# A change to a kernel

A Trainium2 kernel in Tile for eight cores. Each change is traced through the code before it is run; then its result is given, and at the end why.

## The inputs

From the reference program:

~~~python
D_MODEL = 1024
BATCH = 1
SEQ = 256
DEPTH = 2
CHUNK = 64
MEM_LEN = 256
QBLOCK = 128
EPS = 1e-6
DIFF_HEADS = 4
DIFF_DK = 64
DIFF_DV = 2 * DIFF_DK
DIFF_SCALE = DIFF_DK ** -0.5
MLA_HEADS = 4
MLA_NOPE = 128
MLA_ROPE = 64
MLA_DV = 128
MLA_Q_LORA = 256
MLA_KV_LORA = 128
MLA_SCALE = (MLA_NOPE + MLA_ROPE) ** -0.5
ROPE_BASE = 10000.0
EVEN_SPLITS = (DIFF_HEADS * 2 * DIFF_DK, DIFF_HEADS * 2 * DIFF_DK, DIFF_HEADS * DIFF_DV, MLA_Q_LORA, MLA_KV_LORA, MLA_ROPE)
EVEN_IN = sum(EVEN_SPLITS)
EVEN_MIX = DIFF_HEADS * DIFF_DV + MLA_HEADS * MLA_DV
SB_HEADS = 16
SB_DH = 64
SB_WIDTH = SB_HEADS * SB_DH
SB_SCALE = SB_DH ** -0.5
XA_HEADS = 4
XA_DH = D_MODEL // XA_HEADS
D_FF = 4 * D_MODEL
N_EVEN = (DEPTH + 1) // 2
N_ODD = DEPTH // 2
kernel_name = 'chunk_causal_hybrid_diff_mla_stickbreak'
_drawn_inputs = setup_float32
def setup_float32(seed: int = 0) -> dict:
    key = jax.random.key(0)
    ks = iter(jax.random.split(key, 40))
    def nrm(shape, scale):
        return jax.random.normal(next(ks), shape, jnp.float32) * scale
    def gain(shape):
        return 1.0 + nrm(shape, 0.02)
    L, E, O, D = DEPTH, N_EVEN, N_ODD, D_MODEL
    return {
        'x': nrm((BATCH, SEQ, D), 1.0),
        'mem': nrm((BATCH, MEM_LEN, D), 1.0),
        'ev_norm': gain((E, D)),
        'ev_w_in': nrm((E, D, EVEN_IN), D ** -0.5),
        'diff_lq1': nrm((E, DIFF_DK), 0.1),
        'diff_lk1': nrm((E, DIFF_DK), 0.1),
        'diff_lq2': nrm((E, DIFF_DK), 0.1),
        'diff_lk2': nrm((E, DIFF_DK), 0.1),
        'diff_subln': gain((E, DIFF_DV)),
        'mla_g_cq': gain((E, MLA_Q_LORA)),
        'mla_w_uq': nrm((E, MLA_Q_LORA, MLA_HEADS * (MLA_NOPE + MLA_ROPE)), MLA_Q_LORA ** -0.5),
        'mla_g_ckv': gain((E, MLA_KV_LORA)),
        'mla_w_ukv': nrm((E, MLA_KV_LORA, MLA_HEADS * (MLA_NOPE + MLA_DV)), MLA_KV_LORA ** -0.5),
        'ev_w_out': nrm((E, EVEN_MIX, D), EVEN_MIX ** -0.5),
        'od_norm': gain((O, D)),
        'sb_w_in': nrm((O, D, 3 * SB_WIDTH), D ** -0.5),
        'sb_w_out': nrm((O, SB_WIDTH, D), SB_WIDTH ** -0.5),
        'xa_norm': gain((L, D)),
        'xa_mem_norm': gain((L, D)),
        'xa_wq': nrm((L, D, D), D ** -0.5),
        'xa_wkv': nrm((L, D, 2 * D), D ** -0.5),
        'xa_wo': nrm((L, D, D), D ** -0.5),
        'mlp_norm': gain((L, D)),
        'mlp_w1': nrm((L, D, D_FF), D ** -0.5),
        'mlp_w2': nrm((L, D_FF, D), D_FF ** -0.5),
        'final_norm': gain((D,)),
    }
def setup_float32(seed=0):
    import zlib
    import numpy as np
    out = dict(_drawn_inputs(seed))
    spreads = {}
    factors = {'ev_norm': 2.723,
     'diff_lk1': 3.028,
     'diff_lq2': 3.193,
     'diff_subln': 4.658,
     'mla_g_cq': 8.0,
     'mla_g_ckv': 8.0,
     'od_norm': 6.231,
     'xa_norm': 8.0,
     'xa_mem_norm': 8.0,
     'final_norm': 2.793}
    for name, (base, spread) in spreads.items():
        noise = np.random.default_rng([zlib.crc32(name.encode()), seed]).standard_normal(out[name].shape)
        drawn = base * np.exp(spread * noise) if base else spread * noise
        out[name] = __import__('jax').numpy.asarray(drawn.astype(out[name].dtype))
    for name, factor in factors.items():
        out[name] = (out[name] * factor).astype(out[name].dtype)
    return out
def setup_inputs():
    return {k: jnp.asarray(v).astype(jnp.bfloat16) for k, v in setup_float32(0).items()}
~~~

## The kernel

This version passes the check below. Parts that the changes do not touch are left out, as marked.

~~~python
import math
import numpy as np
from concourse import bass, mybir
BF = mybir.dt.bfloat16
F32 = mybir.dt.float32
F32R = mybir.dt.float32r
F16 = mybir.dt.float16
AF = mybir.ActivationFunctionType
OP = mybir.AluOpType
AX = mybir.AxisListType
GROUPS = [list(range(8))]
EPS = 1e-6
NEG = -1e30
C8 = ("core_a", "core_b", "hbm")
C4 = ("core_a", "core_b")
def input_shard_spec():
    return {
        "mla_w_uq": (None, None, C4),
        "mla_w_ukv": (None, None, C4),
        "ev_w_out": (None, None, C8),
        "sb_w_out": (None, None, C8),
        "xa_wq": (None, None, C4),
# ... lines 23 to 30 left out
def _consts():
    i = np.arange(128)
    ident = np.eye(128)
    ntri = -(i[:, None] > i[None, :]).astype(np.float64)
    nones = -np.ones((128, 128))
    mstick = np.where(i[:, None] >= i[None, :], NEG, 0.0)
    zeros = np.zeros((128, 128))
    shared = np.concatenate([ident, ntri, nones, mstick, zeros, mstick], axis=1)
    inv = 10000.0 ** (-np.arange(32, dtype=np.float64) / 32)
    ang = np.arange(256)[None, :] * inv[:, None]
# ... lines 41 to 44 left out
    for r in range(8):
# ... lines 46 to 50 left out
        per[r, :, 256:512] = np.where(mask, 0.0, NEG)
    bft = mybir.dt.np(BF) if hasattr(mybir.dt, "np") else None
    return shared, rope, per, bft
def kernel(tc, ins, outs):
# ... lines 55 to 65 left out
    with ExitStack() as es:
# ... lines 67 to 71 left out
        def W(shape, name, dt=BF, tag=None):
            return wp.tile(shape, dt, name=name, tag=tag or name)
        def PS(shape, dt=F32, tag="ps"):
            t = pp.tile([128, 512 if dt == F32 else 1024], dt, name=tag, tag=tag, bufs=6 if tag == "ps" else 2)
            n = int(np.prod(shape[1:]))
            v = t[0 : shape[0], 0:n]
            if len(shape) == 3:
                v = v.rearrange("p (a b) -> p a b", a=shape[1])
            return v
        def T(shape, name, dt=BF):
            nb = int(np.prod(shape[1:])) * (4 if dt in (F32, F32R) else 2)
            for lim, n in ((64, 16), (512, 8), (1024, 12), (1536, 6), (2048, 4), (4096, 1)):
                if nb <= lim:
                    break
            return sb.tile([shape[0], *shape[1:]], dt, name=name, tag=f"t{lim}", bufs=n)
        dma = nc.sync.dma_start
        act, dve, pe, pool = nc.scalar, nc.vector, nc.tensor, nc.gpsimd
        def mm(o, lhsT, rhs, start, stop):
            pe.matmul(o, lhsT=lhsT, rhs=rhs, start=start, stop=stop)
        ET = mybir.EngineType
# ... lines 92 to 95 left out
        def dma(out, in_):
            i = nc.sync.dma_start(out=out, in_=in_)
            if gate[0] is not None:
                tc.add_manual_dep(i.ins, gate[0], mybir.DependencyInfo(mybir.DependencyClass.Sync, mybir.DependencyReason.DATA), reason="paced load")
            return i
        def mm(o, lhsT, rhs, start, stop):
            gate[1] = pe.matmul(o, lhsT=lhsT, rhs=rhs, start=start, stop=stop)
        def pace():
            gate[0] = gate[1].ins.name
# ... lines 105 to 111 left out
        act.dma_start(out=evr[:], in_=ins["ev_norm"][0].rearrange("(k p) -> k p", p=128))
        ident = cid[:]
        wkr2 = W([128, 8, 128], "wkr2", tag="s2a")
        xg = W([128, 8, 2, 256], "xg", F16, tag="s8a")
# ... lines 116 to 138 left out
        lq = W([1, 4, 64], "lq")
        for i, n in enumerate(["diff_lq1", "diff_lq2", "diff_lk1", "diff_lk2"]):
            dma(out=lq[:, i, :], in_=ins[n][:, :])
        memn = W([128, 2, 1024], "memn")
# ... lines 143 to 153 left out
        def load_rows(ap2d, n):
            nonlocal r0
            dma(out=rows[r0 : r0 + n, :], in_=ap2d)
            r0 += n
            return r0 - n
# ... lines 159 to 168 left out
        L = [dict(), dict()]
        def alloc_l(l):
            d = L[l]
            d["wqx"] = W([128, 8, 256], f"wqx{l}", tag=["wqx0", "s4b"][l])
            d["wox"] = W([128, 8, 128], f"wox{l}")
            d["w1"] = W([128, 8, 512], f"w1{l}")
            d["w2"] = W([128, 4, 1024], f"w2{l}", tag=["w20", "s8a"][l])
        def load_kv(l):
            d = L[l]
            d["wvx"] = W([128, 8, 128], f"wvx{l}", tag="wvx")
            d["wkx"] = W([128, 8, 256], f"wkx{l}", tag="wkx")
            dma(out=d["wvx"][:], in_=ins["xa_wkv"][l][:, bass.ds(pid * 128 + 1024, 128)].rearrange(kpf, p=128))
            dma(out=d["wkx"][:], in_=ins["xa_wkv"][l][:, bass.ds((pid // 2) * 256, 256)].rearrange(kpf, p=128))
        def load_x(l):
            dma(out=L[l]["wqx"][:], in_=ins["xa_wq"][l].rearrange(kpf, p=128))
            dma(out=L[l]["wox"][:], in_=ins["xa_wo"][l].rearrange(kpf, p=128))
        def load_w1(l, k):
            dma(out=L[l]["w1"][:, 4 * k : 4 * k + 4], in_=ins["mlp_w1"][l, 512 * k : 512 * k + 512].rearrange(kpf, p=128))
        def load_w2(l, k):
            dma(out=L[l]["w2"][:, 2 * k : 2 * k + 2], in_=ins["mlp_w2"][l, 256 * k : 256 * k + 256].rearrange(kpf, p=128))
        def load_sbw(i):
            sbw.append(W([128, 8, 128], f"sbw{i}", tag=["wk", "wq", "wv"][i]))
            dma(out=sbw[i][:], in_=ins["sb_w_in"][0, :, bass.ds(pid * 128 + 1024 * i, 128)].rearrange(kpf, p=128))
# ... lines 192 to 212 left out
        def warm(n):
            p = PS([128, 512])
            for i in range(n):
                mm(p, wz[:, 0:128], wz[:], True, True)
        warm(5)
        def rstd_from(o, sums, D, tmp, power=-0.5, bias_t=None, n=128):
            act.activation(out=tmp, in_=sums, func=AF.Ln, scale=1.0 / D, bias=epst[0:n, :])
            if bias_t is None:
                act.activation(out=o, in_=tmp, func=AF.Exp, scale=power)
            else:
                act.activation(out=o, in_=tmp, func=AF.Exp, scale=power, bias=bias_t[0:n, :])
        def acc(o, pairs, stop=True):
            n = len(pairs)
            for i, (l, r) in enumerate(pairs):
                mm(o, l, r, i == 0, stop and i == n - 1)
        def acc_on(dl, pairs):
            for i, (a, b) in enumerate(pairs):
                mm(dl, a, b, False, i == len(pairs) - 1)
        def proj(o, w, sl, rhs):
            acc(o, [(w[:, k, sl], rhs[:, k, :]) for k in range(8)])
        def ev(eng, out, in_, g=None):
            if eng == "a":
                if g is None:
                    act.copy(out=out, in_=in_)
                else:
                    act.activation(out=out, in_=in_, func=AF.Copy, scale=g)
            elif g is None:
                dve.tensor_copy(out=out, in_=in_)
            else:
                dve.tensor_scalar(out=out, in0=in_, scalar1=g, scalar2=None, op0=OP.mult)
        def split_hi(hi, src, g=None):
            ev("a", hi, src, g)
        def split_lo(lo, hi, src, g=None):
            if g is None:
                dve.tensor_tensor(out=lo, in0=src, in1=hi, op=OP.subtract)
            else:
                dve.scalar_tensor_tensor(out=lo, in0=src, scalar=g, in1=hi, op0=OP.mult, op1=OP.subtract)
        def split(hi, lo, src, g=None):
            split_hi(hi, src, g)
            split_lo(lo, hi, src, g)
        HL = ((0, 0), (0, 1), (1, 0))
        def proj2(o, w, sl, rhs):
            acc(o, [(w[:, k, sl], rhs[:, k, h]) for k in range(8) for h in range(2)])
        def sq_act(src, ss, t, jk):
            act.activation(out=jk[:, t], in_=src[:, t], func=AF.Square, accum_out=ss[:, t : t + 1])
        def sq_dve(src, ss, t, jk):
            dve.scalar_tensor_tensor(out=jk[:, t], in0=src[:, t], scalar=1.0, in1=src[:, t], op0=OP.mult, op1=OP.mult, accum_out=ss[:, t : t + 1])
        full = slice(0, 128)
        xss = W([128, 2], "xss", F32)
        xrs = W([128, 2], "xrs", F32)
# ... lines 263 to 268 left out
        for t in range(2):
            for b in range(4):
                for kk in range(2):
                    k = b + 4 * kk
                    pe.transpose(ptr[b][:, kk, t * 128 : t * 128 + 128], xn[:, t, k * 128 : k * 128 + 128], ident)
            if t == 0:
                pe.transpose(pg_, evr[:, :], ident[0:8, 0:8])
                act.copy(out=gev[:], in_=pg_)
        identh = W([128, 128], "identh", F16)
        pool.tensor_copy(out=identh[:], in_=ident)
        dup = W([128, 128], "dup")
        for a in range(2):
            pool.tensor_copy(out=dup[:, 64 * a : 64 * a + 64], in_=ident[:, 0:64])
        for a in range(2):
            pool.tensor_tensor(out=dup[:, 64 * a : 64 * a + 64], in0=dup[:, 64 * a : 64 * a + 64], in1=ident[:, 64:128], op=OP.add)
        xbc = W([128, 256], "xbc", F32)
        pckv, pkr, pdk = PS([128, 256]), PS([128, 256]), PS([128, 256])
        def step(p, w, sl, k):
            for h in range(2):
                mm(p, w[:, k, sl], xg[:, k, h], k == 0 and h == 0, k == 7 and h == 1)
        for k in range(8):
            split(xg[:, k, 0], xg[:, k, 1], ptr[k % 4][:, k // 4], gev[:, k : k + 1])
            if k == 1:
                pool.tensor_copy(out=wkr2[:, :, 0:64], in_=wkr[:, :, 0:64])
                pool.tensor_copy(out=wkr2[:, :, 64:96], in_=wkr[:, :, 32:64])
                pool.tensor_copy(out=wkr2[:, :, 96:128], in_=wkr[:, :, 0:32])
            if k == 3:
                pool.tensor_copy(out=xgo[:, 0:4], in_=xg[:, 0:4, :, bass.ds(half, 128)])
            step(pckv, wc, full, k)
            if k >= 4:
# ... lines 299 to 301 left out
        for t in range(2):
            rb = T([128, 128], "rb", F32)
            act.activation(out=rb[:], in_=onef[:], func=AF.Copy, scale=xrs[:, t : t + 1])
            rbs.append(rb)
        pool.tensor_copy(out=xgo[:, 4:8], in_=xg[:, 4:8, :, bass.ds(half, 128)])
        pbx = PS([128, 256])
        for t in range(2):
# ... lines 309 to 328 left out
        p = PS([128, 4], BF)
        pe.transpose(p, rowse[:, :], ident[0:4, 0:4])
        pb = PS([128, 256])
        mm(pb, oner[:], sq[:], True, True)
# ... lines 333 to 370 left out
        wqr2 = W([128, 2, 128], "wqr2")
        pool.tensor_copy(out=wqr2[:, :, 0:64], in_=wuq[:, :, 128:192])
        pool.tensor_copy(out=wqr2[:, :, 64:96], in_=wuq[:, :, 160:192])
        pool.tensor_copy(out=wqr2[:, :, 96:128], in_=wuq[:, :, 128:160])
        rbm = []
        for t in range(2):
            rb = T([128, 128], "rb", F32)
            pool.tensor_scalar(out=rb[:], in0=onef[:], scalar1=mrs[:, t : t + 1], scalar2=None, op0=OP.mult)
            rbm.append(rb)
        pcq = [PS([128, 128]) for _ in range(2)]
        for c in range(2):
            proj2(pcq[c], wcq, slice(c * 128, c * 128 + 128), xgo)
        cqT = W([128, 2, 2, 128], "cqT", F16)
        sqq = T([128, 2, 128], "sqq", F32R)
        pk2 = PS([128, 256])
        acc(pk2, [(dup, kch[:, 0]), (dup, kch[:, 1])])
        pkn = PS([128, 256])
        acc(pkn, [(wukv[:, 0:128], ckvn[:, h]) for h in range(2)])
        prow = PS([128, 22], BF, "pm")
        pe.transpose(prow, rows[:, :], ident[0:22, 0:22])
        Sd = []
        for h in range(2):
            hs = slice(h * 64, h * 64 + 64)
            Sh = PS([128, 256])
            acc(Sh, [(ident, bias[:, 0:256])] + [(qT[hs, a], kT[hs, b]) for a, b in HL])
            Sd.append(Sh)
        pdv = [PS([128, 128], tag="pm")]
        def dv_mm(t, i0, i1):
            for i in range(i0, i1):
                mm(pdv[t], xg[:, i // 2, i % 2, t * 128 : t * 128 + 128], wv[:, i // 2, :], i == 0, i == 15)
# ... lines 401 to 416 left out
        def softmax_max(S, name, scale=None):
            st = T([128, 4], name + "st", F32)
            dve.tensor_reduce(out=st[:, 0:1], in_=S, axis=AX.X, op=OP.max, negate=True)
            if scale is not None:
                dve.tensor_tensor(out=st[:, 3:4], in0=st[:, 0:1], in1=scale, op=OP.mult)
            return st
        def softmax_exp(S, st, name, scale=None):
            P = T([128, 256], name + "P", F32R)
            if scale is None:
                act.activation(out=P[:], in_=S, func=AF.Exp, bias=st[:, 0:1], accum_out=st[:, 1:2])
            else:
                act.activation(out=P[:], in_=S, func=AF.Exp, bias=st[:, 3:4], scale=scale, accum_out=st[:, 1:2])
            return P
        def recip(st):
            dve.reciprocal(out=st[:, 2:3], in_=st[:, 1:2])
            return st[:, 2:3]
        def diag(r, by=None):
            o = T([128, 128], "dg", F32R)
            if by is None:
                dve.tensor_scalar(out=o[:], in0=identf, scalar1=r, scalar2=None, op0=OP.mult)
            else:
                dve.tensor_scalar(out=o[:], in0=identf, scalar1=r, scalar2=by, op0=OP.mult, op1=OP.mult)
            return o
        def tr_P(o, pairs, eng):
            for e, t in eng:
                p = PS([128, 128])
                acc(p, [(P[:, t * 128 : t * 128 + 128], dg[:]) for P, dg in pairs])
                ev(e, o[:, t], p)
        pqn = PS([128, 128])
        acc(pqn, [(wuq[:, c, 0:128], cqT[:, c, h]) for c in range(2) for h in range(2)])
        pqr = PS([128, 128])
        acc(pqr, [(wqr2[:, c, :], cqT[:, c, h]) for c in range(2) for h in range(2)])
        mem_bc = W([128, 256], "mbc", F32)
        pmb = PS([128, 256], tag="pm")
        for t in range(2):
            mm(pmb[:, t * 128 : t * 128 + 128], rbm[t][:], identf, True, True)
        pmisc = PS([128, 3])
        acc(pmisc[:, 0:2], [(sqq[:, c], oner[:, 0:2]) for c in range(2)])
        mm(pmisc[:, 2:3], onef[0:1, :], ls[:, 3:4], True, True)
        qrf = W([128, 128], "qrf", F32)
# ... lines 457 to 466 left out
        S = PS([128, 256])
        acc(S, [(ident, bias[:, 256:512])] + [(qn[:, a], knT[:, b]) for a, b in HL] + [(qr[:, a], krd[:, b]) for a, b in HL])
        rcq = W([128, 4], "rcq", F32)
        nlam = W([128, 1], "nlam", F32)
# ... lines 471 to 479 left out
        for t in range(2):
            acc(pvm[:, t], [(ckvn[:, h, t * 128 : t * 128 + 128], wukv[:, 128:256]) for h in range(2)])
        dv_mm(0, 10, 16)
        pdv.append(PS([128, 128]))
# ... lines 484 to 496 left out
        def mem_tr(b):
            pmt[b] = PS([128, 2, 256], BF)
            for kk in range(2):
                k = b + 4 * kk
                for t in range(2):
                    pe.transpose(pmt[b][:, kk, t * 128 : t * 128 + 128], memn[:, t, k * 128 : k * 128 + 128], ident)
        mT = W([128, 8, 2, 256], "mT0", F16, tag="mT")
        g_of = lambda l, k: gT[:, g_mem + 8 * l + k : g_mem + 8 * l + k + 1]
# ... lines 505 to 511 left out
        osend = W([128, 3, 128], "osend", F16)
        acc(pod, [(vd[:, h, t], pT[:, t]) for t in range(2) for h in range(2)])
        sqo = T([128, 128], "sqo", F32R)
        act.activation(out=sqo[:], in_=pod, func=AF.Square)
        acc(po, [(vm[:, h, t], pTm[:, t]) for t in range(2) for h in range(2)])
        mem_tr(1)
        dl = [PS([128, 128], tag="pm") for _ in range(2)]
        for t in range(2):
            mm(dl[t], xc[:, t], ident, True, False)
        mm(pb, oner[:], sqo[:], True, True)
        lno = T([128, 128], "lno", F32)
# ... lines 523 to 525 left out
        podg = T([128, 128], "podg", F32)
        ev("d", podg[:], pod, gs[:])
        split(mT[:, 1, 0], mT[:, 1, 1], pmt[1][:, 0], g_of(0, 1))
        rstd_from(rbo[:], pb, 128, lno[:])
        dve.tensor_tensor(out=osend[:, 0], in0=podg[:], in1=rbo[:], op=OP.mult)
        class Exchange:
            def __init__(self, outs_, stream=None):
                self.es = ExitStack()
                self.cc = self.es.enter_context(tc.collective(replica_groups=GROUPS, shared_outs=outs_, sems=len(outs_), stream=stream))
                self.n = 0
            def send(self, sends):
                cc, at = self.cc, self.n
                incs = [cc.remote_dma_broadcast_einops(s[0], s[1], remote_sem=cc.sems[at + i], **{s[3]: s[2]}) for i, s in enumerate(sends)]
                for i, s in enumerate(sends):
                    cc.wait_inc(cc.sems[at + i], incs[i], acquire=[s[0]])
                self.n += len(sends)
            def close(self):
                self.es.close()
        AG = ("R p f -> S p R f", "repeat")
        A2A = ("R p S f -> S p R f", "rearrange")
        def gtile(name, dt=F16):
            return gp.tile([128, 8, 256], dt, name=name, tag="ag", bufs=1)
        def htile(name, dt=F16):
            return gp.tile([128, 8, 128], dt, name=name, tag="ah", bufs=12)
        def flat(ap):
            return ap.rearrange("p a b -> p (a b)")
        def stat_buf(n=256):
            return rp.tile([8, n], F32R, name="sg", tag=f"sg{n}", bufs=3)
        def x_bufs(n):
            return [htile(f"hx{h}") for h in range(n)], stat_buf()
        def h_bufs():
            return [htile(f"hT{t}") for t in range(2)], stat_buf()
        def aps(bufs):
            return [b[:] for b in bufs[0]] + [bufs[1][:]]
        def v_bufs(l):
            L[l]["vt"] = [htile(f"vt{l}{t}") for t in range(2)]
            return [v[:] for v in L[l]["vt"]]
# ... lines 563 to 566 left out
        hb0 = h_bufs()
        ex = Exchange([ogs[c][:] for c in (1, 2, 0)] + aps(xb) + vb + [p[:] for p in pgs] + aps(hb0))
        ex.send([(ogs[c][:], osend[:, c]) + AG for c in (1, 2, 0)])
        def mem_g(l, k):
            g = gT[:, g_mem + 8 * l + k : g_mem + 8 * l + k + 1]
            ev("ad"[k % 2], mT[:, k], pmt[k % 4][:, k // 4], g)
        def mem_g2(k):
            split(mT[:, k, 0], mT[:, k, 1], pmt[k % 4][:, k // 4], gT[:, g_mem + k : g_mem + k + 1])
        def v_mm(l):
            d = L[l]
            if l:
                d["pv"] = PS([128, 256])
                proj(d["pv"], d["wvx"], full, mT)
            else:
                d["pv"] = [PS([128, 128]) for _ in range(2)]
                for t in range(2):
                    acc(d["pv"][t], [(d["wvx"][:, k, :], mT[:, k, 0, t * 128 : t * 128 + 128]) for k in range(8)])
        def v_done(l, ex):
            d = L[l]
            vs = W([128, 256], f"vs{l}", F16)
            if l:
                dve.tensor_tensor(out=vs[:], in0=d["pv"], in1=mem_bc[:], op=OP.mult)
            for t in range(2):
                sl = slice(t * 128, t * 128 + 128)
                if l == 0:
                    dve.tensor_tensor(out=vs[:, sl], in0=d["pv"][t], in1=mem_bc[:, sl], op=OP.mult)
                ex.send([(d["vt"][t][:], vs[:, sl]) + AG])
        def k_mm(l, c):
            d = L[l]
            if c == 0 and l:
                d["KT"] = W([128, 2, 2 - l, 256], f"KT{l}", F16)
                d["pk"] = {}
            d["pk"][c] = PS([128, 256])
            (proj if l else proj2)(d["pk"][c], d["wkx"], slice(c * 128, c * 128 + 128), mT)
        def k_done(l, c, mid=None):
            d = L[l]
            if l:
                dve.tensor_tensor(out=d["KT"][:, c, 0], in0=d["pk"][c], in1=mem_bc[:], op=OP.mult)
            else:
                kf = T([128, 256], "kxf", F32)
                dve.tensor_tensor(out=kf[:], in0=d["pk"][c], in1=mem_bc[:], op=OP.mult)
                split_hi(d["KT"][:, c, 0], kf[:])
                if mid:
                    mid()
                split_lo(d["KT"][:, c, 1], d["KT"][:, c, 0], kf[:])
        def vw_mm(l, i):
            d = L[l]
            if i == 0:
                d["VW"] = W([128, 4, 2, 128], f"VW{l}", F16)
                d["pw"] = {}
            p = d["pw"][i] = PS([128, 2, 128])
            for q in range(2):
                j = 2 * (i % 2) + q
                acc(p[:, q], [(d["vt"][i // 2][:, 2 * j + c, :], d["wox"][:, 2 * j + c, :]) for c in range(2)])
        def vw_done(l, i):
            d = L[l]
            ev("ad"[i % 2], d["VW"][:, 2 * (i % 2) : 2 * (i % 2) + 2, i // 2], d["pw"][i])
        def with_res(n0=0, n=256, tag="ps"):
            dl = PS([128, n], tag=tag)
            mm(dl, identf, res[:, n0 : n0 + n], True, False)
            return dl
        def res_halves():
            return [(with_res(t * 128, 128, "pm"), t * 128, 128) for t in range(2)]
        def stat_out(ps, sg):
            ssend = rp.tile([1, 256], F32R, name="ssend", tag="ssend", bufs=2)
            act.copy(out=ssend[:], in_=ps[0:1, :])
            return (sg[:], ssend[:], "R p f -> S (R p) f", "repeat")
        def keep_res(parts):
            nonlocal res
            new = rp.tile([128, 256], F32, name="res", tag="res")
            for pt, n0, n in parts:
                dve.tensor_copy(out=new[:, n0 : n0 + n], in_=pt)
            res = new
        def update_x(parts, g_idx, lo, bufs, ex, hook=None):
            g = gT[:, g_idx : g_idx + 1]
            hT, sg = bufs
            xs = [T([128, 8, 128], f"xsnd{h}", F16) for h in range(2 if lo else 1)]
            xv = [x[:].rearrange("p (a t) n -> p a t n", t=2) for x in xs]
            sends = [(hT[h][:], x[:]) + A2A for h, x in enumerate(xs)]
            sqs = [T([128, 128], "sqr", F32R) for _ in range(2)]
            for t in range(2):
                x = xv[0][:, :, t]
                ev("da"[t], x[:, 0], parts[t], g)
                dve.tensor_copy(out=x[:, 2:4], in_=x[:, 0].unsqueeze(1).to_broadcast([128, 2, 128]))
                ev("da"[t], x[:, 1], x[:, 0])
            for t in range(2):
                act.activation(out=sqs[t][:], in_=parts[t], func=AF.Square)
            if lo:
                for t in range(2):
                    dve.scalar_tensor_tensor(out=xv[1][:, 0, t], in0=parts[t], scalar=g, in1=xv[0][:, 0, t], op0=OP.mult, op1=OP.subtract)
                dve.tensor_copy(out=xv[1][:, 2:4], in_=xv[1][:, 0].unsqueeze(1).to_broadcast([128, 2, 2, 128]))
                dve.tensor_copy(out=xv[1][:, 1], in_=xv[1][:, 0])
            if hook:
                hook()
            ps = PS([128, 256])
            for t in range(2):
                mm(ps[:, t * 128 : t * 128 + 128], oner[:], sqs[t][:], True, True)
            ex.send(sends + [stat_out(ps, sg)])
            keep_res([(parts[t], t * 128, 128) for t in range(2)])
            return hT, sg
        def update_h(parts, g_idx, bufs, ex, feed=None, hook=None):
            g = gT[:, g_idx : g_idx + 1]
            hb = T([128, 256], "hb", F16)
            hT, sg = bufs
            sqs = []
            for t, (pt, n0, n) in enumerate(parts):
                if feed:
                    feed(t)
                sq = T([128, n], "sqr", F32R)
                sqs.append(sq)
                ev("d", hb[:, n0 : n0 + n], pt, g)
                act.activation(out=sq[:], in_=pt, func=AF.Square)
                ex.send([(hT[t][:], hb[:, n0 : n0 + n]) + AG])
            ps = PS([128, 256])
            for t, (pt, n0, n) in enumerate(parts):
                if t and hook:
                    hook()
                mm(ps[:, n0 : n0 + n], oner[:], sqs[t][:], True, True)
            ex.send([stat_out(ps, sg)])
            ex.close()
            keep_res(parts)
            return hT, sg
        def stat_bc(sg, power, cols=None):
            n = 260 if cols else 256
            p = PS([128, n])
            mm(p[:, 0:256], oner[0:8, :], sg[:], True, True)
            if cols:
                for t in range(2):
                    mm(p[:, 256 + 2 * t : 258 + 2 * t], sg[:, t * 128 : t * 128 + 128], oner[0:8, 0:2], True, True)
            a = T([128, n], "sbl", F32)
            o = T([128, n], "sbo", F32)
            rstd_from(o[:], p, 1024, a[:], power=power)
            return o
        def stat_col(sg, name, bias_t=None):
            p = PS([128, 2])
            mm(p, sg, oner[0:8, 0:2], True, True)
            o = W([128, 2], name, F32)
            rstd_from(o[:, 0:1], p[:, 0:1], 1024, o[:, 1:2], bias_t=bias_t)
            return o[:, 0:1]
        def cross(l, hT, sg, pg, ex, sgo=None):
            d = L[l]
            pq = [PS([128, 128]) for _ in range(2)]
            nh = len(hT)
            q = T([128, 2, nh, 128], "xq", F16)
            if l:
                sgo = T([8, 128], "sgo", F32R)
            def q_mm(c, h):
                for k in range(8):
                    mm(pq[c], d["wqx"][:, k, c * 128 : c * 128 + 128], hT[h][:, k, :], h == 0 and k == 0, h == nh - 1 and k == 7)
            order = [(0, 0), (1, 0), (0, 1), (1, 1)] if nh == 2 else [(0, 0), (1, 0)]
            for c, h in order:
                q_mm(c, h)
                if (c, h) == (0, 0):
                    if l:
                        dve.tensor_copy(out=sgo[:], in_=sg[:, bass.ds(half, 128)])
                        pace()
                        load_w1(1, 1)
                        load_w2(1, 0)
                if h == nh - 1:
                    if nh == 2:
                        split(q[:, c, 0], q[:, c, 1], pq[c])
                    else:
                        ev("ad"[c], q[:, c, 0], pq[c])
            S = PS([128, 256])
            acc(S, [(q[:, 0, 0], d["KT"][:, 0, b]) for b in range(nh)], stop=False)
            sc = stat_col(sgo[:], f"xsc{l}", lnxs)
            rest = [(q[:, 1, 0], d["KT"][:, 1, b]) for b in range(nh)]
            if nh == 2:
                rest += [(q[:, c, 1], d["KT"][:, c, 0]) for c in range(2)]
            acc_on(S, rest)
            st = softmax_max(S, "xa", sc)
            P = softmax_exp(S, st, "xa", sc)
            if l == 0:
                v_mm(0)
                v_done(0, ex)
            else:
                for i in range(4):
                    vw_mm(l, i)
            dg = diag(recip(st))
            pT = T([128, 2, 128], "xpT", F16)
            for t in range(2):
                tr_P(pT, [(P, dg)], (("ad"[t], t),))
                ex.send([(pg[t][:], pT[:, t]) + AG])
            if l:
                for i in range(4):
                    vw_done(l, i)
            d["parts"] = res_halves()
            if l:
                warm(5)
            else:
                for i in range(4):
                    vw_mm(l, i)
                    if i == 0:
                        pace()
                        load_sbw(1)
                for i in range(4):
                    vw_done(l, i)
        def cross_out(l, pg):
            d = L[l]
            parts = d["parts"]
            for kt in range(2):
                for th in range(2):
                    for j in range(4):
                        mm(parts[th][0], d["VW"][:, j, kt, :], pg[kt][:, 2 * j + th, :], False, kt == 1 and j == 3)
            return parts
        def mlp(l, hT, sg, after):
            d = L[l]
            hid = T([128, 2, 4, 128], f"hid{l}")
            banks = [[(PS([128, 4, 128]), range(4))], [(PS([128, 2, 128]), range(0, 2)), (PS([128, 2, 128]), range(2, 4))]]
            rb = [None]
            def act_of(t, p, ms):
                n = len(ms)
                tt = T([128, n, 128], "rls")
                r = rb[0][:, t * 128 : t * 128 + 128].unsqueeze(1).to_broadcast([128, n, 128])
                dve.scalar_tensor_tensor(out=tt[:], in0=p, scalar=0.0, in1=r, op0=OP.max, op1=OP.mult)
                act.activation(out=hid[:, t, ms[0] : ms[0] + n], in_=tt[:], func=AF.Square)
            for t in range(2):
                for p, ms in banks[t]:
                    for i, m in enumerate(ms):
                        acc(p[:, i], [(d["w1"][:, k, m * 128 : m * 128 + 128], hT[t][:, k, :]) for k in range(8)])
                        if t == 0 and m == 2:
                            rb[0] = stat_bc(sg, -0.5)
                    act_of(t, p, ms)
            ms_ = [W([128, 8, 128], f"msnd{t}", tag=f"msnd{t}") for t in range(2)]
            mg = [htile(f"mg{l}{t}", BF) for t in range(2)]
            for t in range(2):
                for i, ms in enumerate([(0, 1), (2, 3), (4, 5)] + ([(6,), (7,)] if t else [(6, 7)])):
                    p = PS([128, len(ms), 128])
                    for q, m in enumerate(ms):
                        acc(p[:, q], [(d["w2"][:, k, m * 128 : m * 128 + 128], hid[:, t, k, :]) for k in range(4)])
                    ev(("dada", "dadda")[t][i], ms_[t][:, ms[0] : ms[-1] + 1], p)
            ex = Exchange([mg[0][:], mg[1][:]] + after)
            ex.send([(mg[t][:], ms_[t][:]) + A2A for t in range(2)])
            return mg, ex
        L[0]["KT"] = W([128, 2, 2, 256], "KT0", F16)
        kseq = (0, 1, 4, 5, 2, 3, 6, 7)
        def mem_mm(k):
            for c in range(2):
                for h in range(2):
                    mm(L[0]["pk"][c], L[0]["wkx"][:, k, c * 128 : c * 128 + 128], mT[:, k, h], k == kseq[0] and h == 0, k == kseq[-1] and h == 1)
        def out_mm(c, last=False):
            for t in range(2):
                for j in range(4):
                    mm(dl[t], wout[:, (4 if c else 0) + j, :], ogs[c][:, 2 * j + t, :], False, last and j == 3)
        mem_tr(2)
        mem_tr(3)
        L[0]["pk"] = {c: PS([128, 256]) for c in range(2)}
        for k in kseq[2:7]:
            mem_g2(k)
        mem_mm(0)
        pace()
        load_w2(0, 0)
        mem_mm(1)
        mem_mm(4)
        out_mm(1)
        out_mm(2)
        out_mm(0, True)
        split(mT[:, 7, 0], mT[:, 7, 1], pmt[3][:, 1], g_of(0, 7))
        hT, sg = update_x(dl, g_xa, True, xb, ex, lambda: [mem_mm(k) for k in (5, 2, 3)])
        mem_mm(6)
        pace()
        load_w2(0, 1)
        load_sbw(0)
        mem_mm(7)
        sgo = T([8, 128], "sgo", F32R)
        k_done(0, 0)
        k_done(0, 1, lambda: dve.tensor_copy(out=sgo[:], in_=sg[:, bass.ds(half, 128)]))
        cross(0, hT, sg, pgs, ex, sgo)
        parts = cross_out(0, pgs)
        mT = W([128, 8, 256], "mT1", F16, tag="mT")
        mem_tr(0)
        mem_tr(1)
        hT, sg = update_h(parts, g_mlp, hb0, ex)
        pace()
        dma(out=cs[:], in_=shared_d[:, 128:768].rearrange("p (a b) -> p a b", a=5))
        alloc_l(1)
        load_kv(1)
        load_sbw(2)
        sbo = W([128, 8, 128], "sbo", tag="s2a")
        dma(out=sbo[:], in_=ins["sb_w_out"][0].rearrange(kpf, p=128))
        parts = res_halves()
        for k in (0, 1, 4, 5):
            mem_g(1, k)
        nxt = h_bufs()
        mg, ex = mlp(0, hT, sg, aps(nxt))
        def mlp_in(t):
            acc_on(parts[t][0], [(ident, mg[t][:, r]) for r in range(8)])
            if t == 0:
                mem_tr(2)
                mem_tr(3)
            else:
                for k in (2, 3, 6, 7):
                    mem_g(1, k)
        q1 = W([128, 256], "q1", F16)
        k1 = W([128, 256], "k1", F16)
        v1 = W([128, 2, 128], "v1", F16)
        pqk = []
        def qk_mm(i, t, ks):
            for k in ks:
                mm(pqk[i][:, t * 128 : t * 128 + 128], sbw[i][:, k, :], nxt[0][t][:, k, :], k == 0, k == 7)
        def early_qk():
            pqk.extend(PS([128, 256]) for _ in range(2))
            qk_mm(0, 0, range(8))
        hT, sg = update_h(parts, g_od, nxt, ex, mlp_in, early_qk)
        pv = [PS([128, 128], tag="pm") for _ in range(2)]
        def v1_mm(t):
            acc(pv[t], [(hT[t][:, k, :], sbw[2][:, k, :]) for k in range(8)])
        qk_mm(1, 0, range(8))
        v1_mm(0)
        qk_mm(0, 1, range(8))
        rb = stat_bc(sg, -0.5, True)
        pace()
        load_x(1)
        load_w1(1, 0)
        qk_mm(1, 1, range(8))
        v1_mm(1)
        H = []
        for h in range(2):
            z = PS([128, 384])
            mm(z, ident, cs[:, 2:5, :].rearrange("p a b -> p (a b)"), True, False)
            H.append((slice(h * 64, h * 64 + 64), z))
        dve.scalar_tensor_tensor(out=q1[:], in0=pqk[0], scalar=0.125, in1=rb[:, 0:256], op0=OP.mult, op1=OP.mult)
        for t in range(2):
            sl = slice(t * 128, t * 128 + 128)
            dve.tensor_tensor(out=k1[:, sl], in0=pqk[1][:, sl], in1=rb[:, sl], op=OP.mult)
        for t in range(2):
            ev("a", v1[:, t], pv[t], rb[:, 256 + 2 * t : 257 + 2 * t])
        for h in range(2):
            hs, z = H[h]
            mm(z[:, 0:256], k1[hs, 0:128], q1[hs, :], False, False)
            mm(z[:, 256:384], k1[hs, 128:256], q1[hs, 128:256], False, True)
        v_mm(1)
        k_mm(1, 0)
        idr = W([128, 2, 128], "idr", F32R)
        for i in range(2):
            pool.tensor_scalar(out=idr[:, i], in0=identf, scalar1=1.0 - 2.0 * i, scalar2=None, op0=OP.mult)
        ZA, SL = [], []
        for hs, z in H:
            za = T([128, 384], "za", F32R)
            dve.tensor_scalar(out=za[:], in0=z, scalar1=40.0, scalar2=None, op0=OP.min)
            e = T([128, 384], "e", F32)
            act.activation(out=e[:], in_=za[:], func=AF.Exp)
            l = T([128, 384], "l", F32R)
            act.activation(out=l[:], in_=e[:], func=AF.Ln, bias=1.0)
            ZA.append(za)
            SL.append(l)
        A = []
        for i, (hs, z) in enumerate(H):
            spb = T([128, 384], "spb")
            dve.tensor_tensor(out=spb[:], in0=z, in1=SL[i][:], op=OP.max)
            c = PS([128, 384])
            mm(c, idr[:, 0], ZA[i][:], True, False)
            mm(c, idr[:, 1], SL[i][:], False, False)
            mm(c[:, 0:256], ntri, spb[:, 0:256], False, False)
            mm(c[:, 128:256], nones, spb[:, 256:384], False, False)
            mm(c[:, 256:384], ntri, spb[:, 256:384], False, True)
            a = T([128, 384], "a", F16)
            act.activation(out=a[:], in_=c, func=AF.Exp)
            A.append(a)
        og1 = gtile("og1")
        vb = v_bufs(1)
        xb = x_bufs(1)
        pgs = [htile(f"pg1{t}") for t in range(2)]
        hb1 = h_bufs()
        ex = Exchange([og1[a * 64 : a * 64 + 64, :, t * 128 : t * 128 + 128] for a in range(2) for t in range(2)] + vb + aps(xb) + [p[:] for p in pgs] + aps(hb1))
        po = [PS([128, 256]) for _ in range(2)]
        o1 = W([128, 256], "o1", F16)
        for i in range(2):
            hs, a = H[i][0], A[i]
            mm(po[i][hs, :], v1[:, 0, hs], a[:, 0:256], True, False)
            mm(po[i][hs, 128:256], v1[:, 1, hs], a[:, 256:384], False, True)
            ev("da"[i], o1[hs, :], po[i][hs, :])
            for t in range(2):
                sl = slice(t * 128, t * 128 + 128)
                ex.send([(og1[hs, :, sl], o1[hs, sl]) + AG])
        v_done(1, ex)
        dl = [with_res(t * 128, 128, "pm") for t in range(2)]
        k_done(1, 0)
        k_mm(1, 1)
        k_done(1, 1)
        for t in range(2):
            acc_on(dl[t], [(sbo[:, k, :], og1[:, k, t * 128 : t * 128 + 128]) for k in range(8)])
        warm(3)
        hT, sg = update_x(dl, g_xa + 1, False, xb, ex)
        warm(2)
        cross(1, hT, sg, pgs, ex)
        parts = cross_out(1, pgs)
        warm(2)
        hT, sg = update_h(parts, g_mlp + 1, hb1, ex)
        pace()
        load_w2(1, 1)
        parts = res_halves()
        fg = [htile(f"fg{t}") for t in range(2)]
        sgs = [stat_buf(128) for _ in range(2)]
        mg, ex = mlp(1, hT, sg, [sgs[0][:], fg[0][:], sgs[1][:], fg[1][:]])
        fs = T([128, 2, 128], "fs", F16)
        fb = T([128, 256], "fb", F16)
        for t, (pt, n0, n) in enumerate(parts):
            acc_on(pt, [(ident, mg[t][:, r]) for r in range(8)])
            sl = slice(n0, n0 + n)
            sq = T([128, n], "sqr", F32R)
            act.activation(out=sq[:], in_=pt, func=AF.Square)
            ev("d", fb[:, sl], pt, gT[:, g_fin : g_fin + 1])
            ps = PS([128, 128])
            mm(ps, oner[:], sq[:], True, True)
            pf = PS([128, 128], F16)
            pe.transpose(pf, fb[:, sl], identh[:])
            ssend = rp.tile([1, 128], F32R, name="ssf", tag="ssf")
            act.copy(out=ssend[:], in_=ps[0:1, :])
            ev("d", fs[:, t], pf)
            ex.send([(sgs[t][:], ssend[:], "R p f -> S (R p) f", "repeat"), (fg[t][:], fs[:, t]) + AG])
        ex.close()
        outv = out[0].rearrange("(t p) d -> p t d", p=128)
        for t in range(2):
            r = stat_col(sgs[t][:], f"rf{t}")
            y = W([128, 1024], f"y{t}", tag=["s2b", "s2a"][t])
            yv = y[:].rearrange("p (r f) -> p r f", r=8)
            if t == 0:
                ev("d", yv, fg[t][:], r)
                nc.sync.dma_start(out=outv[:, t], in_=y[:])
            else:
                ev("d", yv[:, 0:5], fg[t][:, 0:5], r)
                ev("a", yv[:, 5:8], fg[t][:, 5:8], r)
                nc.sync.dma_start(out=outv[:, t, 0:640], in_=y[:, 0:640])
                act.dma_start(out=outv[:, t, 640:1024], in_=y[:, 640:1024])
~~~

## The check

Each version is built for the chip and then run in the instruction-level simulator with its race detector on. The run must end, and the outputs must be finite and agree with the reference within bounds. A version can fail by a data race, a semaphore race, a deadlock, NaN or inf, wrong values, a read of memory that it has not written, or a refusal by the build. The simulator fills memory that was never written with NaN and refuses most reads of bytes that still belong to an earlier tile. Tile gives a tile its slot at its first write; tiles of one tag take their slots in the order in which the code first writes them, while other ready work may be reordered; a deadlock over slots is found when the kernel is built.

## Change 1, to the kernel above

~~~diff
--- before.py
+++ after.py
@@ -789,14 +789,25 @@
                     act_of(t, p, ms)
             ms_ = [W([128, 8, 128], f"msnd{t}", tag=f"msnd{t}") for t in range(2)]
             mg = [htile(f"mg{l}{t}", BF) for t in range(2)]
-            for t in range(2):
-                for i, ms in enumerate([(0, 1), (2, 3), (4, 5)] + ([(6,), (7,)] if t else [(6, 7)])):
-                    p = PS([128, len(ms), 128])
-                    for q, m in enumerate(ms):
-                        acc(p[:, q], [(d["w2"][:, k, m * 128 : m * 128 + 128], hid[:, t, k, :]) for k in range(4)])
-                    ev(("dada", "dadda")[t][i], ms_[t][:, ms[0] : ms[-1] + 1], p)
-            ex = Exchange([mg[0][:], mg[1][:]] + after)
-            ex.send([(mg[t][:], ms_[t][:]) + A2A for t in range(2)])
+            for i in range(4):
+                p = PS([128, 2, 128])
+                for q in range(2):
+                    m = 2 * i + q
+                    acc(p[:, q], [(d["w2"][:, k, m * 128 : m * 128 + 128], hid[:, 0, k, :]) for k in range(4)])
+                ev("da"[i % 2], ms_[0][:, 2 * i : 2 * i + 2], p)
+            w2v = d["w2"][:].rearrange("p k (i a h c) -> p k i a h c", a=2, h=2, c=64)
+            msv = ms_[1][:].rearrange("p (i a) n -> p i a n", a=2)
+            for hf in range(2):
+                rows_ = slice(hf * 64, hf * 64 + 64)
+                for ii in ((0, 1), (2, 3)) if hf == 0 else ((0, 1), (2,), (3,)):
+                    p = PS([128, len(ii), 128])
+                    for q, i in enumerate(ii):
+                        acc(p[:, q], [(w2v[:, k, i, :, hf, :], hid[:, 1, k, :]) for k in range(4)])
+                    for a in range(2):
+                        ev("da"[a], msv[rows_, ii[0] : ii[-1] + 1, a], p[a * 64 : a * 64 + 64])
+            halves = [mg[1][a * 64 : a * 64 + 64] for a in range(2)]
+            ex = Exchange([mg[0][:]] + halves + after)
+            ex.send([(mg[0][:], ms_[0][:]) + A2A] + [(halves[a], ms_[1][a * 64 : a * 64 + 64]) + A2A for a in range(2)])
             return mg, ex
         L[0]["KT"] = W([128, 2, 2, 256], "KT0", F16)
         kseq = (0, 1, 4, 5, 2, 3, 6, 7)
~~~

### Trace

1. The diff has one hunk, inside `mlp`.
   - The w2 loop for t=0 is restated with m = 2*i + q. It touches "ps" banks, `ms_[0]` and `hid[:, 0]`.
   - `w2v` is a new view of `d["w2"]` [128,4,1024]. `msv` is a new view of `ms_[1]` [128,8,128].
   - The t=1 loop now runs over hf in 0..1, with a three-dimensional lhsT. Each bank is evicted in two 64-partition pieces, to rows `hf*64` of `ms_[1]`.
   - `halves` are two partition slices of `mg[1]`.
   - `Exchange` gets one more out, and so one more semaphore. `send` gets three transfers in place of two.

2. The t=0 loop. For i=0, m is 0 and 1, and `ev("d", ms_[0][:, 0:2], p)` follows. For i=1, m is 2 and 3, evicted by "a". For i=3, m is 6 and 7, evicted by "a" to `ms_[0][:, 6:8]`. The old list gave (0,1),(2,3),(4,5),(6,7) with "dada", so these are the same pairs and engines. All eight blocks are written.

3. The index algebra of `w2v`. 1024 = i*2*2*64 gives i=4. A column is i*256 + a*128 + h*64 + c. `w2v[:, k, i, :, hf, :]` is [128, 2, 64] with steps 128 and 1, which is 128 stationary columns in the order a*64+c.
   - hf=0, i=0: columns 0..63, then 128..191. PSUM partitions 0..63 hold block m=0, rows 0..63, and partitions 64..127 hold m=1, rows 0..63.
   - hf=1, i=3: columns 832..895 (m=6, rows 64..127) and 960..1023 (m=7, rows 64..127). The end, 1023, is inside the row.

4. Does the eviction put these where the receiver expects them? `msv[rows_, ii[0] : ii[-1] + 1, a]` has "p (i a) n", so block 2*i+a.
   - hf=0, ii=(0,1), a=0: blocks 0 and 2, rows 0..63, from `p[0:64]`, whose q=0 is i=0 and q=1 is i=1. That is right.
   - hf=0, ii=(2,3), a=1: blocks 5 and 7, rows 0..63.
   - hf=1, ii=(2,), a=0: block 4, rows 64..127, with both sides [64,1,128].
   - hf=1, ii=(3,), a=1: block 7, rows 64..127.

   Each (row half, block) pair is written once: 2 x 8 = 16 pieces, against 2*2*2 + (2+1+1)*2 = 8 + 8. Element for element `ms_[1]` equals the old contents, with the same four-term k sum and the same bf16 rounding.

5. Is the lhsT legal? It is an SBUF bf16 operand, its partitions come from dim 0, and the later dims step along the partition, which is the form the Trainium skill gives for operands (one start and step/count pairs). The contraction is 128 for both operands, and the output is 128 partitions by 128 columns. The gap between column 63 and column 64 makes the column step non-uniform. The skill describes fast weight load as four 32-column chunks with one column step and does not say what happens with a two-level pattern. Nothing printed shows a matmul with an unflattened lhsT, so a builder shape check remains a residual risk rather than a finding.

6. Accumulation bits. For p [128,2,128], q=0 opens with start, runs four matmuls and stops; only then does q=1 start. That second start clears the bank's bits but not its data, and q=0 never accumulates again, so both results stand. The second group writes columns 128..255, and the evictions follow both groups.

7. PSUM banks. Can DVE and ACT collide on one p? a=0 reads partitions 0..63 on DVE, and a=1 reads 64..127 on ACT, in the same bank. These are quadrants 0-1 and 2-3, and the skill's PSUM page measures different quadrants of one bank as clean. The framework also orders two engines on one bank of a tensor. Either of these closes the collision.

8. Slot count for "ps". The new code takes 4 + 2 + 3 = 9 tiles, and the old took 4 + 5 = 9. Each is written, then read, before the sixth following one needs its slot, and no reader is held until after a later allocation. No slot cycle is added.

9. Partition shift. For hf=0, a=1, ACT reads PSUM from 64 and writes SBUF rows from 0. For hf=1, a=0, DVE reads from 0 and writes rows from 64. Starts are 0 or 64, and the count of 64 fits. The Vector hold rule treats input and output start quadrants as separate quantities per memory, so differing starts are a normal case, at most a delay. Each instruction has one tensor input, so the two-SBUF-input hang does not apply. The SBUF output is bf16, so the 4-byte PSUM write rule does not apply either.

10. Semaphore indices. `sems=len(outs_)`. In layer 0 the outs are mg0, half0, half1, hT0, hT1, sg: six. `send` uses 0, 1, 2 and sets n=3. `update_h` then sends hT0 on 3, hT1 on 4 and the stat on 5, which match the outs at those places. In layer 1 the outs are mg0, half0, half1, sgs0, fg0, sgs1, fg1: seven. The loop sends (sgs0, fg0) on 3 and 4, then (sgs1, fg1) on 5 and 6. No semaphore has two senders. The og1 exchange already holds 4+2+3-1+2+3 outs; counted out, that is 4 + 2 (vb) + 2 (one hx and sg) + 2 + 3 = 13, so seven is no new peak.

11. Shapes of the split send. The source `ms_[1][a*64:...]` is [64,8,128] and the destination half is [64,8,128]. "R p S f -> S p R f" leaves p in place, so half a lands in rows a*64 of `mg[1]` at block R of the sender. Two 64-row messages together equal the old 128-row one. The og1 exchange already sends 64-row slices, though with AG rather than A2A.

12. Does any reader see `mg[1]` before both halves arrive? `mm(..., ident, mg[t][:, r])` reads all 128 partitions. `send` does `wait_inc(..., acquire=[s[0]])` for each half, which marks that half as written under the same tile; the read overlaps both and depends on both waits. In layer 1 the same holds for `acc_on(pt, [(ident, mg[t][:, r]) ...])`. This read closes.

13. Does a send read unfinished source rows? Half 0 covers the rows written by hf=0, with four evictions on two engines; half 1 covers hf=1, with six. All are traced before `ex.send`, and the DMA reads overlap exactly those regions. Reuse of msnd1 in layer 1 is ordered by the recorded reads. `mg` slots in "ah" keep their order: mg0, mg1, then `after`.

14. Python details. `for ii in ((0, 1), (2, 3)) if hf == 0 else (...)` parses as one conditional iterable. `rows_` does not shadow `rows`, and the `i`, `q`, `a` names are local to `mlp`.

15. Weighing. No ordering, index or slot fault was found. The riskiest new access is the full-partition read of `mg[1]` after two separate arrivals, closed by the per-half `acquire=[s[0]]`. What remains open is whether the builder takes a three-dimensional lhsT and a 64-row A2A. The forecast is a pass, with a build refusal as the likeliest alternative.

Verdict before the run: it passes the check (chance of passing: 77 in 100).

### Result

The version was refused by the build.

~~~text
AssertionError: matmul: the stationary operand (lhsT) lowers to [[4096, 128], [128, 2], [1, 64]], which must be a [K, M] pattern with exactly one free dimension (got 3 dims including the partition dim); slice or rearrange lhsT so its free dims merge (the compiler back end: "RHS AP can only have one free dimension")
~~~

## Trying a fix

The message refuses a stationary operand of three dims, [[4096, 128], [128, 2], [1, 64]]. That is `w2v[:, k, i, :, hf, :]` in the t=1 loop: 128 partitions 4096 elements apart, two output blocks 128 columns apart, and 64 adjacent columns in each. The free dims do not merge, because 64 columns end 64 short of the next block. Step 5 left this check as a risk. A repair needs stationary operands with one free dim while each `p[:, q]` still gathers one row half of two blocks. Indexing the block too gives 64 adjacent columns, whose product belongs in `p[a * 64 : a * 64 + 64, q]`. Mending the `acc` call keeps the evictions and the split send. The other printed `lhsT` operands have one free dim.

~~~diff
--- before.py
+++ after.py
@@ -803,5 +803,6 @@
                     p = PS([128, len(ii), 128])
                     for q, i in enumerate(ii):
-                        acc(p[:, q], [(w2v[:, k, i, :, hf, :], hid[:, 1, k, :]) for k in range(4)])
+                        for a in range(2):
+                            acc(p[a * 64 : a * 64 + 64, q], [(w2v[:, k, i, a, hf, :], hid[:, 1, k, :]) for k in range(4)])
                     for a in range(2):
                         ev("da"[a], msv[rows_, ii[0] : ii[-1] + 1, a], p[a * 64 : a * 64 + 64])
~~~

Each operand becomes [128, 64] with step 1, and `po[i][hs, :]` already takes 64-column products at partition 64. The two `a` groups write different quadrants, so neither start clears the other's bits, and q=0 is complete before q=1 starts. Matmuls per 128-column product double from 4 to 8; the nine "ps" tiles and the semaphores stay. The main risk is a second fault hidden by the refusal, in the 64-row A2A or in the evictions that shift partitions. Neither looks wrong, so a pass is likely. Chance of passing: 86 in 100.

The patched version passed the check.

The run confirms that 64-column operands pass the build and that the values agree, with the split send and the shifted evictions intact; the patched version was not run on a chip. The patch cures the fault and adds no order. It gives up the 128-column operand, so t=1 issues 64 matmuls in place of 32. No other printed line needs mending.

## Why change 1 failed

The deciding rule, which the build states, is that the stationary operand of one matmul has exactly one free dimension. Before the change, `d["w2"][:, k, m * 128 : m * 128 + 128]` kept it, since a block's 128 columns are adjacent. Fixing the `h` axis between `a` and `c` cut each block into a run of 64, and two such runs have no common step. Fixing `a` as well leaves one run.

On a chip. The build refuses this version, so no program exists and nothing reaches a chip.

The trace in hindsight. Step 5 reached the very operand and misjudged it. Step 3 had derived it as "[128, 2, 64] with steps 128 and 1", and step 5 accepted it on "the form the Trainium skill gives for operands". That form is what an operand encoding can hold in general; it does not show that the build takes every such form as a stationary operand. The step left the rest as "a residual risk rather than a finding".

Its own remarks could have weighed more. Every lhsT printed in the kernel before the change slices down to one run per partition, so no line was a precedent. The skill's row on fast weight load, which the step cites, speaks of a single column step.

Step 15 repeated the doubt and still ranked the later read of `mg[1]` as riskiest. The recounts of steps 4, 8 and 10 hold: 16 block pieces, 9 "ps" tiles, and six, seven and 13 outs. The second open doubt, the 64-row A2A, is settled for the check: the patched version keeps those sends unchanged and passes.

To carry over. When a change regroups the columns of a matmul's lhsT, for instance by fixing a middle axis, write out its step and count pairs and check that the free axes merge into one. Where they do not, one matmul for each run, written to its own quadrants of the output, is one way to keep the split.
